# A change to a kernel

A Trainium2 kernel in Tile. Each change is traced through the code before it is run; then its result is given, and at the end why.

## The inputs

From the reference program:

~~~python
D_MODEL = 1024
BATCH = 1
SEQ = 256
DEPTH = 1
GLA_HEADS = 4
GLA_DK = 128
GLA_DV = 256
GLA_RANK = 16
GLA_TAU = 16.0
GLA_CHUNK = 64
GLA_QK = GLA_HEADS * GLA_DK
GLA_V = GLA_HEADS * GLA_DV
SGU_GROUPS = 8
SGU_CH = D_MODEL // SGU_GROUPS
SGU_W = SGU_GROUPS * SGU_CH
SGU_CHUNK = 128
PEER_HEADS = 8
PEER_NKEYS = 128
PEER_NEXP = PEER_NKEYS * PEER_NKEYS
PEER_DQ = 256
PEER_TOPK = 16
PEER_BLOCK = 128
EPS = 1e-6
IN_SIZES = (GLA_QK, GLA_QK, GLA_V, GLA_V, GLA_RANK, SGU_W, SGU_W, D_MODEL, D_MODEL)
IN_WIDTH = sum(IN_SIZES)
IN_SPLITS = [int(s) for s in np.cumsum(IN_SIZES)[:-1]]
DEPTH_2 = 2
GRID_W = 64
CTX_LEN = 256
ROPE_THETA = 10000.0
Q_BLOCK = 128
MLA_HEADS = 4
MLA_Q_RANK = 256
MLA_KV_RANK = 128
MLA_NOPE = 64
MLA_ROPE = 32
MLA_V = 64
DIFF_HEADS = 4
DIFF_QK = 32
DIFF_V = 2 * DIFF_QK
GQA_HEADS = 8
GQA_KV_HEADS = 2
GQA_DIM = 64
GQA_GROUP = GQA_HEADS // GQA_KV_HEADS
MIX_WIDTH = MLA_HEADS * MLA_V + DIFF_HEADS * DIFF_V + GQA_HEADS * GQA_DIM
def setup_inputs(seed=0):
    out = dict(first_inputs(seed))
    for name, value in second_inputs(seed + 1).items():
        if name != "x":
            out[name + "_2"] = value
    return out
def setup_inputs(seed=0):
    import zlib
    import numpy as np
    out = dict(_drawn_inputs(seed))
    spreads = {}
    factors = {'b_ada': 4.124,
     'norm1_w': 8.0,
     'w_alpha_up': 2.741,
     'b_alpha': 8.0,
     'gla_norm_w': 8.0,
     'sgu_ln_w': 8.0,
     'sgu_ln_b': 8.0,
     'sgu_b': 8.0,
     'norm2_w': 8.0,
     'peer_w_q': 8.0,
     'peer_keys1': 8.0,
     'peer_keys2': 8.0,
     'peer_down': 8.0,
     'peer_up': 8.0,
     'final_norm_w': 2.899,
     'g_attn_pre_2': 2.919,
     'g_mla_q_2': 8.0,
     'g_mla_kv_2': 6.572,
     'lambda_q2_2': 4.18,
     'lambda_k2_2': 7.059,
     'g_diff_sub_2': 24.616,
     'g_gqa_q_2': 8.0,
     'g_gqa_k_2': 8.0,
     'g_ffn_post_2': 2.893,
     'g_attn_post_2': 4.615,
     'lambda_q1_2': 8.0,
     'lambda_k1_2': 8.0}
    for name, (base, spread) in spreads.items():
        noise = np.random.default_rng([zlib.crc32(name.encode()), seed]).standard_normal(out[name].shape)
        drawn = base * np.exp(spread * noise) if base else spread * noise
        out[name] = __import__('jax').numpy.asarray(drawn.astype(out[name].dtype))
    for name, factor in factors.items():
        out[name] = (out[name] * factor).astype(out[name].dtype)
    return out
~~~

## The kernel

This version passes the check below. Parts that the changes do not touch are left out, as marked.

~~~python
import math
from contextlib import ExitStack
import numpy as np
import concourse.bass as bass
import concourse.tile as tile
from concourse import mybir
from concourse._compat import with_exitstack
F32 = mybir.dt.float32
F32R = mybir.dt.float32r
I32 = mybir.dt.int32
BF16 = mybir.dt.bfloat16
U32 = mybir.dt.uint32
# ... lines 13 to 16 left out
P = 128
T = 256
D = 1024
KD = 8
EPS = 1e-6
FFN = 2816
U = 1024
NFT = FFN // 128
MLA_SCALE = 1.0 / math.sqrt(96)
DIFF_SCALE = 1.0 / math.sqrt(32)
GQA_SCALE = 1.0 / math.sqrt(64)
# ... lines 28 to 37 left out
               ("apre", 16), ("apost", 16), ("fpre", 16), ("fpost", 16), ("sgu_b", 8)])
_layout(ROWS, [("gla", 1024), ("lnw", 1024), ("lnb", 1024), ("fin", 1024)]
        + [(f"{n}{l}", w) for l in range(2) for n, w in
           (("mq", 256), ("mkv", 128), ("dsub", 64), ("gq", 64), ("gk", 64),
            ("lq1", 32), ("lk1", 32), ("lq2", 32), ("lk2", 32))])
_layout(CST, [("ident", 128), ("tri", 128), ("iota", 16),
              ("cs", 64), ("ss", 64), ("cl", 128), ("sl", 128)])
def drain(g):
    for _ in g:
        pass
def merge(*gens):
    live = [[0.0, i, g] for i, g in enumerate(gens)]
    while live:
        e = min(live)
        try:
# ... lines 53 to 58 stand in the diff
def chain(*gens):
    for g in gens:
        yield from g
class Kern:
    def __init__(self, ctx, tc, a):
        self.tc, self.nc, self.a, self.ctx = tc, tc.nc, a, ctx
        self.dbg = a.get("_dbg")
    def dump(self, name, ap):
        if self.dbg is not None and name in self.dbg:
            self.nc.sync.dma_start(out=self.dbg[name], in_=ap)
    def dump2(self, name, ts):
        if self.dbg is not None and name in self.dbg:
            for t in range(2):
                self.nc.sync.dma_start(out=self.dbg[name][:, t, :], in_=ts[t])
    def pool(self, ctx, name, bufs=1, **kw):
        p = ctx.enter_context(self.tc.tile_pool(name=name, bufs=bufs, **kw))
        if DBG_POOLS is not None:
            DBG_POOLS.append((name, p))
        return p
    def setup(self):
        nc, a = self.nc, self.a
        self.per = self.pool(self.ctx, "per")
        self.small = self.pool(self.ctx, "small", 4)
        self.raw = self.pool(self.ctx, "raw", 4)
        self.rowp = self.pool(self.ctx, "rowp", 2)
        self.ps = self.pool(self.ctx, "ps", 4, space=PSUM)
        self.acc = self.pool(self.ctx, "acc", 4, space=PSUM)
        per = self.per
        self.xt = per.tile([P, 2, D], F32, name="xt")
        self.cvec = per.tile([P, KD, 3], F32, name="cvec")
# ... lines 89 to 91 left out
        for t in range(2):
            nc.sync.dma_start(out=self.xt[:, t, :], in_=a["x"][t * P:(t + 1) * P, :])
# ... lines 94 to 98 left out
        th = self.small.tile([P, KD, 3], F32, tag="cv", name="cvt")
        self.sil = per.tile([P, KD, 3], F32, name="sil")
        nc.scalar.activation(th, self.cvec, AF.Tanh, scale=0.5)
        nc.vector.scalar_tensor_tensor(self.sil, th, 1.0, self.cvec, op0=ALU.add, op1=ALU.mult)
        self.lhs1 = per.tile([P, KD, 32], F32, name="lhs1")
        self.lhs2 = per.tile([P, KD, 32], F32, name="lhs2")
# ... lines 105 to 119 left out
    def load(self, src, n=U):
        t = self.raw.tile([P, U], F32, tag="raw", name="raw")
        self.nc.sync.dma_start(out=t[:, :n], in_=src)
        return t
    def weight(self, src, n, split):
        nc = self.nc
        raw = self.load(src, n)
# ... lines 127 to 139 left out
    def sl(op, f):
# ... lines 141 to 145 left out
    def pst(self, shape, name="ps"):
        return self._ps(self.ps, shape, "ps", name)
# ... lines 148 to 158 left out
    def act_acc(self, name="acc"):
        return self.acc.tile([P, 512], F32, tag="acc", name=name)
    def ada_group(self, w, g, lhs, nv, mod, bias):
        nc = self.nc
        ps = self.pst([P, 512], "ada")
# ... lines 164 to 217 left out
    def operand(self, pool, shape, tag, split, bufs=None):
        kw = {} if bufs is None else {"bufs": bufs}
        if split:
            return (pool.tile(shape, F32R, tag=tag + "h", name=tag + "h", **kw),
                    pool.tile(shape, F32R, tag=tag + "l", name=tag + "l", **kw))
        return (pool.tile(shape, F32, tag=tag, name=tag, **kw),)
    def put(self, op, f, src, scale=1.0):
        nc = self.nc
        if scale == 1.0:
            nc.scalar.copy(f(op[0]), src)
        else:
            nc.scalar.activation(f(op[0]), src, AF.Copy, scale=scale)
        if len(op) == 2:
            if scale == 1.0:
                nc.vector.tensor_sub(f(op[1]), src, f(op[0]).bitcast(F32))
            else:
                nc.vector.scalar_tensor_tensor(f(op[1]), src, scale, f(op[0]).bitcast(F32),
                                               op0=ALU.mult, op1=ALU.subtract)
    def norm_T(self, x, s_col, b_col, op, name):
# ... lines 237 to 244 left out
        for kp in range(4):
# ... lines 246 to 250 left out
            for q in range(2):
                k = 2 * kp + q
                nc.scalar.activation(op[0][:, k, :], ps[:, q, :], AF.Identity,
                                     scale=s_col[:, k:k + 1], bias=b_col[:, k:k + 1])
                if len(op) == 2:
                    tmp = self.scratch()[:, :T]
# ... lines 257 to 260 left out
    def tok_T(self, xtok, op, scale=1.0):
# ... lines 262 to 270 left out
    def tok_block(self, op, src, N, split, pool=None, tag=None):
        pss = [self._ps(self.ps if pool is None else pool, [P, N], "ps" if tag is None else tag, f"blk{t}") for t in range(2)]
        nu = 4
        for u in range(nu):
            w = self.weight(src[u], 2 * N, split)
            wv = self.sl(w, lambda z: z[:, :2 * N].rearrange("p (k n) -> p k n", k=2))
            for t in range(2):
                for k in range(2):
                    kk = u * 2 + k
                    self.mm(pss[t], self.pairs(self.sl(op, lambda z: z[:, kk, t * P:(t + 1) * P]),
                                               self.sl(wv, lambda z: z[:, k, :])),
                            kk == 0, kk == KD - 1)
            yield (2.6 if split else 3.4) * N / 512
        self.blk = pss
    def block1(self):
        nc, a = self.nc, self.a
        with ExitStack() as cs:
            self.hilo = self.pool(cs, "hiloA", 3)
            A = self.pool(cs, "A", 17)
            self.scratch = lambda: A.tile([P, D], F32, tag="b4", name="scr")
            self.h2 = self.peer.tile([P, 2, D], F32, name="h2")
            drain(self.ada_group(a["w_ada"], 0, self.lhs1, 1, self.mod1, self.col("b_ada")))
# ... lines 293 to 295 left out
            hT = self.operand(A, [P, KD, T], "hT", True, bufs=1)
            drain(self.norm_T(self.xt, s1, m[:, 0:8], hT, "n1"))
# ... lines 298 to 305 left out
            drain(self.tok_T(lambda t: self.mg[t], mT, 0.5))
            for b in range(2):
                drain(self.tok_block(mT, a["w1b"][12 + b], 512, True))
                for t in range(2):
                    sl = slice(b * 512, (b + 1) * 512)
                    tmp = self.scratch()[:, :512]
# ... lines 312 to 320 left out
    def proj1(self, A, hT):
        nc, a = self.nc, self.a
        w1 = a["w1b"]
        split = True
# ... lines 325 to 342 left out
        ps = self.pst([P, T], "alr")
# ... lines 344 to 397 left out
        for b in range(2):
            blk = yield from block(b)
# ... lines 400 to 403 left out
        for b in range(2):
            blk = yield from block(2 + b)
# ... lines 406 to 412 left out
        for b in range(2):
            blk = yield from block(4 + b)
# ... lines 415 to 417 left out
        for b in range(2):
            blk = yield from block(6 + b)
# ... lines 420 to 422 left out
        for b in range(2):
            blk = yield from block(8 + b)
            for t in range(2):
                th = self.scratch()[:, :512]
                nc.scalar.activation(th, blk[t], AF.Tanh, scale=0.5)
                sl = slice(b * 512, (b + 1) * 512)
                nc.vector.scalar_tensor_tensor(o[t][:, sl], th, 1.0, o[t][:, sl], op0=ALU.add, op1=ALU.mult)
        for b in range(2):
            blk = yield from block(10 + b)
            for t in range(2):
                th = self.scratch()[:, :512]
                nc.scalar.activation(th, blk[t], AF.Tanh, scale=0.5)
                sl = slice(b * 512, (b + 1) * 512)
# ... lines 436 to 529 left out
    def topk(self, A):
        nc, a = self.nc, self.a
        hT = self.operand(A, [P, KD, T], "hT", True)
# ... lines 533 to 537 left out
        self.slots = []
        for h in range(8):
# ... lines 540 to 548 left out
            for t in range(2):
# ... lines 550 to 552 left out
                sc = A.tile([P, 2, P], F32, tag="sc", name="sc", bufs=4)
# ... lines 554 to 595 left out
        nc.vector.tensor_tensor(oh, oh, vif.unsqueeze(2).to_broadcast([P, 2, 16, 16]), op=ALU.mult)
# ... lines 597 to 652 left out
    def layer_consts(self, W, l):
# ... lines 654 to 664 left out
        pr = self.small.tile([P, 2, 32], F32, tag="lpr", name="lpr", bufs=1)
        for i in range(2):
            nc.vector.tensor_mul(pr[:, i, :], d[f"lq{i + 1}"], d[f"lk{i + 1}"])
        nc.vector.reduce_sum(lam, pr, axis=AX.X)
# ... lines 669 to 684 left out
    def w4(W, n):
        return W.tile([P, 1024], F32, tag="w4", name="w4", bufs=7)[:, :n]
    def rope(self, dst, src, H, hd, key, W):
        nc = self.nc
        half = hd // 2
        cs = self.c("cs" if key == "s" else "cl").rearrange("p (t d) -> p t d", t=2)
        sn = self.c("ss" if key == "s" else "sl").rearrange("p (t d) -> p t d", t=2)
        t2 = self.w4(W, 1024).rearrange("p (t d) -> p t d", t=2)[:, :, :H * hd].rearrange("p t (h d) -> p t h d", h=H)
        for t in range(2):
            nc.vector.tensor_tensor(t2[:, t, :, 0:half], src[:, t, :, half:hd],
                                    sn[:, t, 0:half].unsqueeze(1).to_broadcast([P, H, half]), op=ALU.mult)
            nc.vector.tensor_tensor(t2[:, t, :, half:hd], src[:, t, :, 0:half],
                                    sn[:, t, half:hd].unsqueeze(1).to_broadcast([P, H, half]), op=ALU.mult)
            nc.vector.tensor_tensor(src[:, t], src[:, t], cs[:, t, :].unsqueeze(1).to_broadcast([P, H, hd]), op=ALU.mult)
            for d, f in dst(t):
                nc.vector.tensor_tensor(d, f(src[:, t]), f(t2[:, t]), op=ALU.add)
    def transposed(self, srcs, rows):
        ps = self.pst([rows, len(srcs), P], "tr")
        for i, s in enumerate(srcs):
            self.nc.tensor.transpose(ps[:, i, :], s, self.ident)
        return ps
    def lowrank(self, W, src, n, g, tag):
        nc = self.nc
        ss = self.small.tile([P, 2], F32, tag="ss", name="ss")
        cn = self.w4(W, 512).rearrange("p (t d) -> p t d", t=2)
        for t in range(2):
            junk = self.rowp.tile([P, D], BF16, tag="junk", name="junk", bufs=1)
            nc.scalar.activation(junk[:, :n], src[:, t, :], AF.Square, accum_out=ss[:, t:t + 1])
        r = self.rstd(ss, 2, n, tag)
        for t in range(2):
            nc.vector.scalar_tensor_tensor(cn[:, t, :n], src[:, t, :], r[:, t:t + 1], g, op0=ALU.mult, op1=ALU.mult)
        nf = n // P
        ct = self.w4(W, 512).rearrange("p (t d) -> p t d", t=2)
        ps = self.pst([P, nf, 2, P], "lr")
        for f in range(nf):
            for t in range(2):
                nc.tensor.transpose(ps[:, f, t, :], cn[:, t, f * P:(f + 1) * P], self.ident)
        nc.scalar.copy(ct[:, :nf, :], ps.rearrange("p f t c -> p f (t c)"))
        return ct
    def gqa_norm(self, W, src, H, g, tag):
        nc = self.nc
        sq = self.w4(W, 1024).rearrange("p (t d) -> p t d", t=2)[:, :, :H * 64].rearrange("p t (h d) -> p t h d", h=H)
        rr = self.small.tile([P, 2 * H], F32, tag=f"rr{H}", name="rr", bufs=2)
        rv = rr.rearrange("p (t h) -> p t h", t=2)
        for t in range(2):
            nc.scalar.activation(sq[:, t], src[:, t], AF.Square)
            nc.vector.reduce_sum(rv[:, t, :], sq[:, t], axis=AX.X)
        self.rstd(rr, 2 * H, 64, tag)
        for t in range(2):
            nc.vector.tensor_tensor(src[:, t], src[:, t], g.unsqueeze(1).to_broadcast([P, H, 64]), op=ALU.mult)
            nc.vector.tensor_tensor(src[:, t], src[:, t], rv[:, t, :].unsqueeze(2).to_broadcast([P, H, 64]), op=ALU.mult)
    def stack(self, W, src, order):
        nc = self.nc
        s = self.w4(W, 768).rearrange("p (h x d) -> p h x d", h=8, x=3)
        sr = s.bitcast(F32R)
        i = order.index("h")
        for x, o in enumerate(order):
            if o == "h":
# ... lines 743 to 859 stand in the diff
        for i, kT in enumerate(keys):
            self.mm(ps[:, i * T:(i + 1) * T], self.pairs(lhs, kT), True, True)
        st = self.small.tile([P, 2], F32, tag="sst", name="sst", bufs=12)
        nc.vector.tensor_reduce(st[:, 0:1], ps, axis=AX.X, op=ALU.max, negate=True)
        pr = self.Q.tile([P, nk * T], F32, tag="prob", name="prob", bufs=5)
        nc.scalar.activation(pr, ps, AF.Exp, bias=st[:, 0:1], accum_out=st[:, 1:2])
# ... lines 866 to 877 stand in the diff
        for j in range(2 * nk):
            nc.tensor.transpose(ps[:, j, :], pr[:, j * P:(j + 1) * P], self.ident)
        if eng:
            nc.scalar.copy(PT[:, :2 * nk, qt * P:(qt + 1) * P], ps)
        else:
            nc.vector.tensor_copy(PT[:, :2 * nk, qt * P:(qt + 1) * P], ps)
    def attn_diff(self, st, l, W, kvs, dd):
        nc, d = self.nc, st["d"]
        qdS = self.q["qdS"]
        nk = len(kvs)
        for h in range(4):
            PT = self.w4(W, 1024).rearrange("p (j q) -> p j q", j=4)
            rec = []
            for qt in range(2):
                qs = slice(qt * P, (qt + 1) * P)
                (p0, s0), (p1, s1) = [self.softmax(W, (qdS[:, 2 * h + s, qs],), [(k["kdS"][:, 2 * h + s, :],) for k in kvs], nk)
                                      for s in range(2)]
                c = self.small.tile([P, 2], F32, tag="nls", name="nls", bufs=6)
                nc.vector.reciprocal(c[:, 0:1], s1)
                nc.vector.scalar_tensor_tensor(c[:, 0:1], c[:, 0:1], s0, d["nlam"], op0=ALU.mult, op1=ALU.mult)
                nc.vector.reciprocal(c[:, 1:2], s0)
                nc.vector.scalar_tensor_tensor(p0, p1, c[:, 0:1], p0, op0=ALU.mult, op1=ALU.add)
                rec.append(c[:, 1:2])
                self.probT(p0, PT, qt, nk, True)
                yield 2.0
            po = self.pst([P, 2, 64], "pd")
            for qt in range(2):
                for j in range(2 * nk):
                    kv = kvs[j // 2]
                    nc.tensor.matmul(po[:, qt, :], PT[:, j, qt * P:(qt + 1) * P],
                                     kv["kB"][:, j % 2, h * 64:(h + 1) * 64], start=j == 0, stop=j == 2 * nk - 1)
                nc.vector.tensor_scalar(dd[:, qt, h, :], po[:, qt, :], rec[qt], None, op0=ALU.mult)
            yield 1.5
    def attn_pair(self, st, W, yT, tile_i, qf, kf, vf, kvs):
        nc = self.nc
        nk = len(kvs)
        PTs = []
        for i in range(2):
            PT = self.w4(W, 1024).rearrange("p (j q) -> p j q", j=4)
            PTs.append(PT)
            for qt in range(2):
                qs = slice(qt * P, (qt + 1) * P)
                pr, s = self.softmax(W, self.sl(qf(i), lambda z: z[:, qs]), [kf(k, i) for k in kvs], nk)
                r = self.small.tile([P, 1], F32, tag="rs", name="rs", bufs=6)
                nc.vector.reciprocal(r, s)
                self.scale_rows(pr, r, st, 2 * i + qt)
                self.probT(pr, PT, qt, nk, qt == 0)
                yield 2.0
        po = self.pst([P, T], "po")
        for j in range(2 * nk):
            for i in range(2):
                nc.tensor.matmul(po[64 * i:64 * i + 64, :], vf(kvs[j // 2], j % 2, i), PTs[i][:, j, :],
# ... lines 930 to 939 stand in the diff
        sqf = sq.rearrange("p t (h d) -> p t h d", h=4)
        for t in range(2):
            nc.scalar.activation(sqf[:, t], dd[:, t], AF.Square)
            nc.vector.reduce_sum(ss[:, 4 * t:4 * t + 4], sqf[:, t], axis=AX.X)
        self.rstd(ss, 8, 64, f"ds{l}")
        nc.vector.tensor_tensor(ddf, ddf, ss.unsqueeze(2).to_broadcast([P, 8, 64]), op=ALU.mult)
        nc.vector.tensor_tensor(ddf, ddf, d["dsub"].unsqueeze(1).to_broadcast([P, 8, 64]), op=ALU.mult)
        ps = self.pst([P, 2, 2, P], "ddT")
        for f in range(2):
            for t in range(2):
                nc.tensor.transpose(ps[:, f, t, :], dd[:, t, 2 * f:2 * f + 2, :].rearrange("p h d -> p (h d)"), self.ident)
        self.put(yT, lambda z: z[:, 2:4, :], ps.rearrange("p f t c -> p f (t c)"))
        qmT, qgT = self.q["qmT"], self.q["qgT"]
        for hp in range(2):
            yield from self.attn_pair(
                st, W, yT, hp, lambda i: self.sl(qmT, lambda z: z[:, 2 * hp + i, :]),
                lambda k, i: self.sl(k["kmT"], lambda z: z[:, 2 * hp + i, :]),
                lambda k, kt, i: k["vm"][:, kt, 2 * hp + i, :], kvs)
        for hp in range(4):
            g = hp // 2
            rw = slice(64 * g, 64 * g + 64)
            yield from self.attn_pair(
                st, W, yT, 4 + hp, lambda i: self.sl(qgT, lambda z: z[rw, (2 * hp + i) % 4, :]),
                lambda k, i: self.sl(k["kgT"], lambda z: z[rw, 0, :]),
                lambda k, kt, i: k["kB"][:, kt, 384 + 64 * g:384 + 64 * g + 64], kvs)
# ... lines 965 to 983 stand in the diff
        x = st["x"]
        st["d"] = self.layer_consts(W, l)
        cc = self.attn_cols(st, l)
# ... lines 987 to 1006 stand in the diff
            yield from self.tok_block(yT, a["w2o"][l, b], 512, split, self.acc, "acc")
            for t in range(2):
                banks[t][b] = self.blk[t]
        self.post(x, banks, gv, "pa")
        self.dump(f"{st['n']}a{l}", x)
        yield 3.0
        fT = self.operand(W, [P, KD, T], "bT", split)
        yield from self.norm_T(x, cc[:, 2, :], m[:, 24:32], fT, "f")
        gv = self.bcast_row(self.scratch(), cc[:, 3, :])
        banks = [[self.act_acc(f"f{t}{b}") for b in range(2)] for t in range(2)]
        with ExitStack() as fs:
            F = self.pool(fs, f"F{st['n']}{l}")
            outer = self.hilo
            if split:
                self.hilo = self.pool(fs, f"hiloF{l}", 5)
            for ft in range(NFT):
                ps = self.pst([P, 2, T], "gu")
                for g in range(2):
                    w = self.weight(a["wgu"][l, ft, g], U, split)
                    wv = self.sl(w, lambda z: z.rearrange("p (k n) -> p k n", k=8))
                    for k in range(KD):
                        self.mm(ps[:, g, :], self.pairs(self.sl(wv, lambda z: z[:, k, :]),
                                                        self.sl(fT, lambda z: z[:, k, :])), k == 0, k == KD - 1)
                th = F.tile([P, T], F32, tag="fth", name="fth", bufs=2)
                nc.scalar.activation(th, ps[:, 0, :], AF.Tanh, scale=0.5)
                nc.vector.scalar_tensor_tensor(th, th, 1.0, ps[:, 0, :], op0=ALU.add, op1=ALU.mult)
                hid = self.operand(F, [P, T], "hid", split, bufs=3)
                if split:
                    h32 = F.tile([P, T], F32, tag="h32", name="h32", bufs=2)
                    nc.vector.scalar_tensor_tensor(h32, th, 0.5, ps[:, 1, :], op0=ALU.mult, op1=ALU.mult)
                    nc.scalar.copy(hid[0], h32)
# ... lines 1038 to 1040 left out
                yield 5.1 if split else 6.8
                wd = self.weight(a["wd"][l, ft], U, split)
                for t in range(2):
                    for b in range(2):
                        self.mm(banks[t][b], self.pairs(self.sl(hid, lambda z: z[:, t * P:(t + 1) * P]),
                                                        self.sl(wd, lambda z: z[:, b * 512:(b + 1) * 512])),
                                ft == 0, ft == NFT - 1)
                yield 2.6 if split else 3.4
            self.hilo = outer
        self.post(x, banks, gv, "pf")
        self.dump(f"{st['n']}{l}", x)
        yield 3.0
    def run(self):
        nc, a = self.nc, self.a
        self.setup()
        self.b2 = self.pool(self.ctx, "b2")
        def ada2(l):
            return chain(*[self.ada_group(a["w_ada2"][l], g, self.lhs2, 2, self.mod2[l], self.col("b_ada2", 48 * l, 48))
                           for g in range(3)])
        with ExitStack() as cs:
            self.peer = self.pool(cs, "peer")
            self.block1()
            self.ring = self.pool(cs, "ring", 7)
            self.dot = self.ring.tile([P, 2, P], F32, name="dot", bufs=1)
            with ExitStack() as ts:
                self.hilo = self.pool(ts, "hiloT", 3)
                A = self.pool(ts, "T")
                self.scratch = lambda: A.tile([P, D], F32, tag="scr", name="scr", bufs=2)
                merge(self.topk(A), slow(ada2(0), 4.0))
            B = self.pool(cs, "B")
# ... lines 1071 to 1077 stand in the diff
                sc["x"] = cx
                nc.sync.dma_start(out=cx, in_=a["ctx"].rearrange("(t p) d -> p t d", t=2))
                yield from self.layer(sc, 0, W, self.b2)
                yield from ada2(1)
                yield from self.layer(sc, 1, W, self.b2, only_kv=True)
            merge(self.peer_gen(), ctx_gen())
        with ExitStack() as cs:
# ... lines 1085 to 1091 stand in the diff
                    drain(self.layer(sx, l, W, KVx))
            for t in range(2):
                nc.sync.dma_start(out=a["out"][t * P:(t + 1) * P, :], in_=self.xt[:, t, :])
@with_exitstack
def body(ctx, tc, a):
    Kern(ctx, tc, a).run()
def _rope_tables():
    f = np.float32
    t = np.arange(T)
    row, col = (t // 64).astype(f), (t % 64).astype(f)
    out = []
    for rot in (32, 64):
        q = rot // 4
        inv = (f(10000.0) ** (-np.arange(q, dtype=f) / f(q))).astype(f)
        ang = np.concatenate([row[:, None] * inv, col[:, None] * inv], axis=1).astype(f)
        c, s = np.cos(ang).astype(f), np.sin(ang).astype(f)
        for z in (np.concatenate([c, c], 1), np.concatenate([-s, s], 1)):
            out.append(z.reshape(2, P, rot).transpose(1, 0, 2).reshape(P, 2 * rot))
    return out
def _constants():
# ... lines 1112 to 1114 left out
    same = (i[:, None] // 64) == (i[None, :] // 64)
# ... lines 1116 to 1118 left out
    msk = np.stack([low & same, low], 1).astype(np.int32)
# ... lines 1120 to 1122 left out
def _units(w):
    p = _pk(w)
    return np.stack([p[:, 2 * u:2 * u + 2].reshape(P, -1) for u in range(4)])
def _col(v):
    return v.reshape(-1, P).T
def _layout_inputs(i):
# ... lines 1129 to 1132 left out
    r["cvec"] = np.stack([_col(i["c"][0]), _col(i["c_2"][0]), _col(i["c_ctx_2"])], 2)
# ... lines 1134 to 1161 left out
    for l in range(2):
        w = i["w_in_2"][l]
        q_a, ckv, dq, dk, dv, gq, gk, gv = (w[:, s:e] for s, e in (
# ... lines 1165 to 1196 left out
~~~

## The check

Each version is built for the chip and then run in the instruction-level simulator with its race detector on. The run must end, and the outputs must be finite and agree with the reference within bounds. A version can fail by a data race, a semaphore race, a deadlock, NaN or inf, wrong values, a read of memory that it has not written, or a refusal by the build. The simulator fills memory that was never written with NaN and refuses most reads of bytes that still belong to an earlier tile. Tile gives a tile its slot at its first write; tiles of one tag take their slots in the order in which the code first writes them, while other ready work may be reordered; a deadlock over slots is found when the kernel is built. The race detector takes semaphore waits and drains, with what follows from them, as order. Queue order serves between TensorE's matmuls and transposes, except in the row-tile case below; on another engine it does not order a compute instruction's write after an earlier compute instruction's read, whatever the distance. It also counts as data races, when nothing orders them, two engines on one PSUM bank and 32-partition quadrant, reads included; two matmuls from different row tiles of one tiling mode into one bank and quadrant; and two Pool instructions in which different Q7 cores both read or both write the same 16 partitions, the cores being counted from each operand's start partition. A wait on an engine's compute instruction covers its earlier compute instructions. Most reads of SBUF or PSUM bytes last written under another tensor's name are refused, padding included.

## Change 1, to the kernel above

~~~diff
--- before.py
+++ after.py
@@ -53,6 +53,18 @@
             e[0] += next(e[2])
         except StopIteration:
             live.remove(e)
+def together(*gens):
+    live = [[0.0, i, g] for i, g in enumerate(gens)]
+    now = 0.0
+    while live:
+        e = min(live)
+        if e[0] > now:
+            yield e[0] - now
+            now = e[0]
+        try:
+            e[0] += next(e[2])
+        except StopIteration:
+            live.remove(e)
 def slow(g, f):
     for y in g:
         yield y * f
@@ -743,117 +755,144 @@
                 nc.scalar.copy(sr[:, :, x, :], src)
         nc.vector.tensor_sub(sr[:, :, order.index("l"), :], src, s[:, :, i, :])
         return s
-    def kv_tok(self, st, l, W, K, op):
-        nc, a, d = self.nc, self.a, st["d"]
+    def project(self, op, src, N, split, dst):
+        yield from self.tok_block(op, src, N, split, self.acc, "acc")
+        dst.append(self.blk)
+    def keys_diff(self, st, K, kA, kd, n):
+        nc = self.nc
+        if st["rope"]:
+            self.rope(lambda t: [(kd[:, t], lambda z: z)], kd, 8, 32, "s", self.W)
+            yield 1.0
+        kdS = K.tile([96, 8, T], F32R, tag=f"kdS{n}", name=f"kdS{n}")
+        for t in range(2):
+            yield from self.stack_T(kd[:, t], "hlh", kdS, t)
+        return kdS
+    def stack_T(self, src, order, dst, t):
+        s = self.stack(self.W, src, order)
+        yield 0.6
+        for b in range(2):
+            ps = self.transposed([s[:, 4 * b + i].rearrange("p x d -> p (x d)") for i in range(4)], 96)
+            self.nc.scalar.copy(dst[:, 4 * b:4 * b + 4, t * P:(t + 1) * P], ps)
+        yield 1.0
+    def kv_gen(self, st, l, K, op, proj):
+        nc, a, d, W = self.nc, self.a, st["d"], self.W
+        split, rope, n = st["split"], st["rope"], st["n"]
+        kv = st[f"kv{l}"] = {}
+        kA = W.tile([P, 2, 160], F32, tag="kA", name="kA", bufs=1)
+        kd = self.w4(W, 512).rearrange("p (t h d) -> p t h d", t=2, h=8)
+        kB = kv["kB"] = K.tile([P, 2, 512], F32, tag=f"kB{n}", name=f"kB{n}")
+        vm = kv["vm"] = K.tile([P, 2, 4, 64], F32, tag=f"vm{n}", name=f"vm{n}")
+        yield from self.tok_block(op, a["w2a"][l], 416, split, self.acc, "acc")
+        for t in range(2):
+            nc.scalar.copy(kd[:, t], self.blk[t][:, 160:416].rearrange("p (h d) -> p h d", h=8))
+            nc.scalar.copy(kA[:, t, :], self.blk[t][:, 0:160])
+        def diff():
+            kv["kdS"] = yield from self.keys_diff(st, K, kA, kd, n)
+        yield from together(proj[0], diff())
+        def mla():
+            ct = self.lowrank(W, kA[:, :, 0:128], 128, d["mkv"], f"kv{l}")
+            wkvb = self.load(a["wkvb"][l], 512)[:, :512]
+            yield 2.0
+            km = self.w4(W, 768).rearrange("p (t h d) -> p t h d", t=2, h=4)
+            for t in range(2):
+                ps = self.pst([P, 512], "kvb")
+                nc.tensor.matmul(ps, ct[:, 0, t * P:(t + 1) * P], wkvb, start=True, stop=True)
+                pv = ps.rearrange("p (h x d) -> p h x d", h=4, x=2)
+                nc.scalar.copy(km[:, t, :, 0:64], pv[:, :, 0, :])
+                nc.scalar.copy(vm[:, t, :, :], pv[:, :, 1, :])
+            kpe = kA[:, :, 128:160].unsqueeze(2)
+            if rope:
+                self.rope(lambda t: [(kpe[:, t], lambda z: z)], kpe, 1, 32, "s", W)
+            for t in range(2):
+                nc.vector.tensor_copy(km[:, t, :, 64:96], kpe[:, t].to_broadcast([P, 4, 32]))
+            yield 2.0
+            kv["kmT"] = kmT = self.operand(K, [96, 4, T], f"kmT{n}", True)
+            for t in range(2):
+                self.put(kmT, lambda z: z[:, :, t * P:(t + 1) * P],
+                         self.transposed([km[:, t, h, :] for h in range(4)], 96))
+            yield 1.5
+        def gqa():
+            gk = kB[:, :, 256:384].rearrange("p t (h d) -> p t h d", h=2)
+            self.gqa_norm(W, gk, 2, d["gk"], f"gk{l}")
+            yield 1.0
+            if rope:
+                self.rope(lambda t: [(gk[:, t], lambda z: z)], gk, 2, 64, "l", W)
+                yield 1.0
+            kv["kgT"] = kgT = self.operand(K, [P, 1, T], f"kgT{n}", True)
+            self.put(kgT, lambda z: z[:, 0, :].rearrange("p (t c) -> p t c", t=2),
+                     self.transposed([kB[:, t, 256:384] for t in range(2)], P))
+            yield 1.0
+        def projB():
+            yield from self.tok_block(op, a["w2b"][l], 512, split, self.acc, "acc")
+            for t in range(2):
+                nc.scalar.copy(kB[:, t, :], self.blk[t])
+        yield from together(projB(), proj[1])
+        yield from together(proj[2], mla())
+        self.late = gqa
+    def q_gens(self, st, l, Q, op):
+        nc, a, d, W = self.nc, self.a, st["d"], self.W
         split, rope = st["split"], st["rope"]
-        kA = self.w4(W, 832).rearrange("p (t d) -> p t d", t=2)
-        n = f"{st['n']}{l}"
-        kB = K.tile([P, 2, 512], F32, name=f"kB{n}")
-        keep = st["keep"]
-        km = (K.tile([P, 768], F32, name=f"km{n}") if keep else self.w4(W, 768)).rearrange("p (t h d) -> p t h d", t=2, h=4)
-        vm = K.tile([P, 2, 4, 64], F32, name=f"vm{n}")
-        kd = (K.tile([P, 512], F32, name=f"kd{n}") if keep else self.w4(W, 512)).rearrange("p (t h d) -> p t h d", t=2, h=8)
-        yield from self.tok_block(op, a["w2a"][l], 416, split)
-        for t in range(2):
-            nc.scalar.copy(kA[:, t, 0:160], self.blk[t][:, 0:160])
-            nc.scalar.copy(kd[:, t], self.blk[t][:, 160:416].rearrange("p (h d) -> p h d", h=8))
-        yield from self.tok_block(op, a["w2b"][l], 512, split)
-        for t in range(2):
-            nc.scalar.copy(kB[:, t, :], self.blk[t])
-        if rope:
-            self.rope(lambda t: [(kd[:, t], lambda z: z)], kd, 8, 32, "s", W)
-        ct = self.lowrank(W, kA[:, :, 0:128], 128, d["mkv"], f"kv{l}")
-        wkvb = self.load(a["wkvb"][l], 512)[:, :512]
-        yield 2.0
-        for t in range(2):
-            ps = self.pst([P, 512], "kvb")
-            nc.tensor.matmul(ps, ct[:, 0, t * P:(t + 1) * P], wkvb, start=True, stop=True)
-            pv = ps.rearrange("p (h x d) -> p h x d", h=4, x=2)
-            nc.scalar.copy(km[:, t, :, 0:64], pv[:, :, 0, :])
-            nc.scalar.copy(vm[:, t, :, :], pv[:, :, 1, :])
-        kpe = kA[:, :, 128:160].unsqueeze(2)
-        if rope:
-            self.rope(lambda t: [(kpe[:, t], lambda z: z)], kpe, 1, 32, "s", W)
-        for t in range(2):
-            nc.vector.tensor_copy(km[:, t, :, 64:96], kpe[:, t].to_broadcast([P, 4, 32]))
-        gk = kB[:, :, 256:384].rearrange("p t (h d) -> p t h d", h=2)
-        self.gqa_norm(W, gk, 2, d["gk"], f"gk{l}")
-        if rope:
-            self.rope(lambda t: [(gk[:, t], lambda z: z)], gk, 2, 64, "l", W)
-        yield 2.0
-        st[f"kv{l}"] = dict(kB=kB, km=km, vm=vm, kd=kd)
-    def kv_T(self, kv, W, K, n):
-        nc = self.nc
-        kmT = self.operand(K, [96, 4, T], f"kmT{n}", True)
-        kdS = K.tile([96, 8, T], F32R, name=f"kdS{n}")
-        kgT = self.operand(K, [P, 1, T], f"kgT{n}", True)
-        for t in range(2):
-            ts = slice(t * P, (t + 1) * P)
-            s = self.stack(W, kv["kd"][:, t], "hlh")
-            for b in range(2):
-                ps = self.transposed([s[:, 4 * b + i].rearrange("p x d -> p (x d)") for i in range(4)], 96)
-                nc.scalar.copy(kdS[:, 4 * b:4 * b + 4, ts], ps)
-            self.put(kmT, lambda z: z[:, :, ts], self.transposed([kv["km"][:, t, h, :] for h in range(4)], 96))
-            self.put(kgT, lambda z: z[:, :, ts], self.transposed([kv["kB"][:, t, 256:384]], P))
+        q = self.q = {}
+        qA = Q.tile([P, 2, 512], F32, name="qA")
+        qB = Q.tile([P, 2, 512], F32, name="qB")
+        dq = qA[:, :, 256:512].rearrange("p t (h d) -> p t h d", h=8)
+        def projA():
+            yield from self.tok_block(op, a["w2c"][l, 0], 512, split, self.acc, "acc")
+            for t in range(2):
+                nc.scalar.activation(qA[:, t, 256:512], self.blk[t][:, 256:512], AF.Copy, scale=DIFF_SCALE)
+                nc.scalar.copy(qA[:, t, 0:256], self.blk[t][:, 0:256])
+        def diff():
+            if rope:
+                self.rope(lambda t: [(dq[:, t], lambda z: z)], dq, 8, 32, "s", W)
+                yield 1.0
+            q["qdS"] = Q.tile([96, 8, T], F32R, name="qdS")
+            for t in range(2):
+                yield from self.stack_T(dq[:, t], "hhl", q["qdS"], t)
+        def projB():
+            yield from self.tok_block(op, a["w2c"][l, 1], 512, split, self.acc, "acc")
+            for t in range(2):
+                nc.scalar.copy(qB[:, t, :], self.blk[t])
+        def mla():
+            ct = self.lowrank(W, qA[:, :, 0:256], 256, d["mq"], f"q{l}")
+            wqb = self.load(a["wqb"][l].rearrange("p k n -> p (k n)"), 768)[:, :768].rearrange("p (k n) -> p k n", k=2)
             yield 2.0
-        kv.update(kmT=kmT, kdS=kdS, kgT=kgT)
-    def q_part(self, st, l, W, Q, op):
-        nc, a, d = self.nc, self.a, st["d"]
-        split, rope = st["split"], st["rope"]
-        qA = self.w4(W, 1024).rearrange("p (t d) -> p t d", t=2)
-        qB = self.w4(W, 1024).rearrange("p (t d) -> p t d", t=2)
-        yield from self.tok_block(op, a["w2c"][l, 0], 512, split)
-        dq = qA[:, :, 256:512].rearrange("p t (h d) -> p t h d", h=8)
-        for t in range(2):
-            nc.scalar.copy(qA[:, t, 0:256], self.blk[t][:, 0:256])
-            nc.scalar.activation(qA[:, t, 256:512], self.blk[t][:, 256:512], AF.Copy, scale=DIFF_SCALE)
-        if rope:
-            self.rope(lambda t: [(dq[:, t], lambda z: z)], dq, 8, 32, "s", W)
-        qdS = Q.tile([96, 8, T], F32R, name="qdS")
-        for t in range(2):
-            s = self.stack(W, dq[:, t], "hhl")
-            for b in range(2):
-                ps = self.transposed([s[:, 4 * b + i].rearrange("p x d -> p (x d)") for i in range(4)], 96)
-                nc.scalar.copy(qdS[:, 4 * b:4 * b + 4, t * P:(t + 1) * P], ps)
-        self.q = dict(qdS=qdS)
-        yield from self.tok_block(op, a["w2c"][l, 1], 512, split)
-        for t in range(2):
-            nc.scalar.copy(qB[:, t, :], self.blk[t])
-        ct = self.lowrank(W, qA[:, :, 0:256], 256, d["mq"], f"q{l}")
-        yield 2.0
-        wqb = self.load(a["wqb"][l].rearrange("p k n -> p (k n)"), 768)[:, :768].rearrange("p (k n) -> p k n", k=2)
-        qm = self.w4(W, 768).rearrange("p (t h d) -> p t h d", t=2, h=4)
-        for t in range(2):
-            ps = self.pst([P, 384], "qb")
-            for f in range(2):
-                nc.tensor.matmul(ps, ct[:, f, t * P:(t + 1) * P], wqb[:, f, :], start=f == 0, stop=f == 1)
-            nc.scalar.activation(qm[:, t], ps.rearrange("p (h d) -> p h d", h=4), AF.Copy, scale=MLA_SCALE)
-        if rope:
-            qpe = qm[:, :, :, 64:96]
-            self.rope(lambda t: [(qpe[:, t], lambda z: z)], qpe, 4, 32, "s", W)
-        qmT = self.operand(Q, [96, 4, T], "qmT", True)
-        for t in range(2):
-            self.put(qmT, lambda z: z[:, :, t * P:(t + 1) * P], self.transposed([qm[:, t, h, :] for h in range(4)], 96))
-        yield 2.0
-        gq = qB.rearrange("p t (h d) -> p t h d", h=8)
-        g = self.small.tile([P, 64], F32, tag="gqs", name="gqs", bufs=1)
-        nc.vector.tensor_scalar(g, d["gq"], GQA_SCALE, None, op0=ALU.mult)
-        self.gqa_norm(W, gq, 8, g, f"gq{l}")
-        qg = self.w4(W, 1024).rearrange("p (t a k d) -> p t a k d", t=2, a=4, k=2)
-        def halves(k):
-            return lambda z: z[:, 4 * k:4 * k + 4, :]
-        if rope:
-            self.rope(lambda t: [(qg[:, t, :, k, :], halves(k)) for k in range(2)], gq, 8, 64, "l", W)
-        else:
-            for t in range(2):
-                for k in range(2):
-                    nc.vector.tensor_copy(qg[:, t, :, k, :], gq[:, t, 4 * k:4 * k + 4, :])
-        qgT = self.operand(Q, [P, 4, T], "qgT", True)
-        for t in range(2):
-            self.put(qgT, lambda z: z[:, :, t * P:(t + 1) * P],
-                     self.transposed([qg[:, t, i].rearrange("p k d -> p (k d)") for i in range(4)], P))
-        yield 2.0
-        self.q.update(qmT=qmT, qgT=qgT)
+            qm = self.w4(W, 768).rearrange("p (t h d) -> p t h d", t=2, h=4)
+            for t in range(2):
+                ps = self.pst([P, 384], "qb")
+                for f in range(2):
+                    nc.tensor.matmul(ps, ct[:, f, t * P:(t + 1) * P], wqb[:, f, :], start=f == 0, stop=f == 1)
+                nc.scalar.activation(qm[:, t], ps.rearrange("p (h d) -> p h d", h=4), AF.Copy, scale=MLA_SCALE)
+            yield 2.0
+            if rope:
+                qpe = qm[:, :, :, 64:96]
+                self.rope(lambda t: [(qpe[:, t], lambda z: z)], qpe, 4, 32, "s", W)
+                yield 1.0
+            q["qmT"] = qmT = self.operand(Q, [96, 4, T], "qmT", True)
+            for t in range(2):
+                self.put(qmT, lambda z: z[:, :, t * P:(t + 1) * P], self.transposed([qm[:, t, h, :] for h in range(4)], 96))
+            yield 2.0
+        def gqa():
+            gq = qB.rearrange("p t (h d) -> p t h d", h=8)
+            g = self.small.tile([P, 64], F32, tag="gqs", name="gqs", bufs=1)
+            nc.vector.tensor_scalar(g, d["gq"], GQA_SCALE, None, op0=ALU.mult)
+            self.gqa_norm(W, gq, 8, g, f"gq{l}")
+            yield 3.0
+            qg = self.w4(W, 1024).rearrange("p (t a k d) -> p t a k d", t=2, a=4, k=2)
+            def halves(k):
+                return lambda z: z[:, 4 * k:4 * k + 4, :]
+            if rope:
+                self.rope(lambda t: [(qg[:, t, :, k, :], halves(k)) for k in range(2)], gq, 8, 64, "l", W)
+                yield 3.0
+            else:
+                for t in range(2):
+                    for k in range(2):
+                        nc.vector.tensor_copy(qg[:, t, :, k, :], gq[:, t, 4 * k:4 * k + 4, :])
+            q["qgT"] = qgT = self.operand(Q, [P, 4, T], "qgT", True)
+            for t in range(2):
+                self.put(qgT, lambda z: z[:, :, t * P:(t + 1) * P],
+                         self.transposed([qg[:, t, i].rearrange("p k d -> p (k d)") for i in range(4)], P))
+            yield 2.0
+        return projA, diff, projB, mla, gqa
     def softmax(self, W, lhs, keys, nk):
         nc = self.nc
         ps = self._ps(self.acc, [P, nk * T], "acc", "S")
@@ -866,12 +905,10 @@
         return pr, st[:, 1:2]
     def scale_rows(self, x, r, st, i):
         nc = self.nc
-        if not st["split"]:
+        if not st["split"] or i % 2:
             nc.scalar.activation(x, x, AF.Copy, scale=r)
-        elif i == 0:
+        else:
             nc.vector.tensor_scalar(x, x, r, None, op0=ALU.mult)
-        else:
-            nc.gpsimd.tensor_scalar(x, x, r, None, op0=ALU.mult)
     def probT(self, pr, PT, qt, nk, eng):
         nc = self.nc
         ps = self.pst([P, 2 * nk, P], "PT")
@@ -930,10 +967,10 @@
                                  start=j == 0, stop=j == 2 * nk - 1)
         self.put(yT, lambda z: z[:, tile_i, :], po)
         yield 2.0
-    def attention(self, st, l, W, kvs, yT):
+    def attention(self, st, l, W, kvs, yT, beside):
         nc, d = self.nc, st["d"]
         dd = self.Q.tile([P, 2, 4, 64], F32, tag="dd", name="dd", bufs=1)
-        yield from self.attn_diff(st, l, W, kvs, dd)
+        yield from together(self.attn_diff(st, l, W, kvs, dd), beside)
         sq = self.w4(W, 512).rearrange("p (t d) -> p t d", t=2)
         ss = self.small.tile([P, 8], F32, tag="ssd", name="ssd", bufs=2)
         ddf = dd.rearrange("p t h d -> p (t h) d")
@@ -965,19 +1002,18 @@
     def post(self, x, banks, gv, name):
         nc = self.nc
         ss = self.small.tile([P, 2, 2], F32, tag="ssp", name="ssp", bufs=2)
+        tmp = [self.scratch() for t in range(2)]
         for t in range(2):
             for b in range(2):
+                sl = slice(b * 512, (b + 1) * 512)
                 junk = self.rowp.tile([P, D], BF16, tag="junk", name="junk", bufs=1)
                 nc.scalar.activation(junk[:, :512], banks[t][b], AF.Square, accum_out=ss[:, t, b:b + 1])
+                nc.vector.tensor_mul(tmp[t][:, sl], banks[t][b], gv[:, sl])
         r = self.small.tile([P, 2], F32, tag="ss", name="ss")
         nc.vector.tensor_add(r, ss[:, :, 0], ss[:, :, 1])
         self.rstd(r, 2, D, name)
         for t in range(2):
-            for b in range(2):
-                sl = slice(b * 512, (b + 1) * 512)
-                tmp = self.scratch()[:, :512]
-                nc.vector.scalar_tensor_tensor(tmp, banks[t][b], r[:, t:t + 1], gv[:, sl], op0=ALU.mult, op1=ALU.mult)
-                nc.gpsimd.tensor_add(x[:, t, sl], x[:, t, sl], tmp)
+            nc.vector.scalar_tensor_tensor(x[:, t, :], tmp[t], r[:, t:t + 1], x[:, t, :], op0=ALU.mult, op1=ALU.add)
     def layer(self, st, l, W, K, only_kv=False):
         nc, a = self.nc, self.a
         split = st["split"]
@@ -987,20 +1023,19 @@
         m = self.mod2[l][:, st["v"], :]
         hT = self.operand(W, [P, KD, T], "bT", split)
         yield from self.norm_T(x, cc[:, 0, :], m[:, 0:8], hT, "b")
-        yield from self.kv_tok(st, l, W, K, hT)
+        self.W = W
         if only_kv:
+            nothing = [iter(())] * 3
+            yield from self.kv_gen(st, l, K, hT, nothing)
+            yield from self.late()
             return
         with ExitStack() as qs:
             Q = self.Q = self.pool(qs, f"Q{st['n']}{l}")
-            KT = self.pool(qs, f"KT{st['n']}{l}")
-            yield from self.kv_T(st[f"kv{l}"], W, KT, "s")
-            kvs = [st[f"kv{l}"]]
-            if "other" in st:
-                kvs.append(dict(st["other"][f"kv{l}"]))
-                yield from self.kv_T(kvs[1], W, KT, "o")
-            yield from self.q_part(st, l, W, Q, hT)
+            pA, diff, pB, mla, gqa = self.q_gens(st, l, Q, hT)
+            yield from self.kv_gen(st, l, K, hT, [pA(), diff(), pB()])
+            kvs = [st[f"kv{l}"]] + ([st["other"][f"kv{l}"]] if "other" in st else [])
             yT = self.operand(W, [P, KD, T], "bT", split)
-            yield from self.attention(st, l, W, kvs, yT)
+            yield from self.attention(st, l, W, kvs, yT, chain(mla(), self.late(), gqa()))
         gv = self.bcast_row(self.scratch(), cc[:, 1, :])
         banks = [[None, None], [None, None]]
         for b in range(2):
@@ -1071,7 +1106,7 @@
             W = self.pool(cs, "Wc", 1)
             self.scratch = lambda: self.w4(W, D)
             self.hilo = None
-            self.sc = dict(n="xc", v=1, split=False, rope=False, keep=True)
+            self.sc = dict(n="xc", v=1, split=False, rope=False)
             def ctx_gen():
                 cx = B.tile([P, 2, D], F32, name="cx")
                 sc = self.sc
@@ -1085,7 +1120,7 @@
             W = self.pool(cs, "Wx")
             self.scratch = lambda: self.w4(W, D)
             self.hilo = self.pool(cs, "hiloC", 3)
-            sx = dict(n="x", x=self.xt, v=0, split=True, rope=True, keep=False, other=self.sc)
+            sx = dict(n="x", x=self.xt, v=0, split=True, rope=True, other=self.sc)
             for l in range(2):
                 with ExitStack() as ks:
                     KVx = self.pool(ks, f"KVx{l}")
~~~

### Trace

1. The hunks in order.
 - `together` is added: a time-ordered interleave that yields.
 - `kv_tok`, `kv_T` and `q_part` give way to `project`, `keys_diff`, `stack_T`, `kv_gen` and `q_gens`. Projections move from `ps` to `acc`. New or changed tags in K are `kB{n}`, `vm{n}`, `kdS{n}`, `kmT{n}h/l` and `kgT{n}h/l`, and `kA` in W.
 - `scale_rows` loses its GpSimd branch.
 - `attention` runs `beside` together with `attn_diff`.
 - `post` multiplies the banks by `gv` first, then updates `x` in one VectorE op per t.
 - `layer` drops pool `KT` and calls the new generators.
 - `sc` and `sx` lose `keep`.

2. `together`: entries are `[time, i, g]`, and i is unique, so `min` never compares generators. With `nothing = [iter(())] * 3`, `next` raises StopIteration and the entry is removed. The first member of each pair has i = 0 and starts first. `diff()` in `kv_gen` stores its return value through `yield from`, and the wrapper ends normally. Nothing breaks here.

3. Can `self.blk` be overwritten between its assignment and its use? `tok_block` sets `self.blk = pss` after its last yield, and `projA`, both `projB` and `kv_gen` read it before any further yield. Its readers therefore see their own pair.

4. `acc` slots: the pool has 4, and each `tok_block` takes 2. The first block of `kv_gen` is copied out at once into `kd` and `kA`. `projA` takes 2, then kv `projB` 2, then q `projB` 2, each evacuated straight after. The other members of each pair (`diff`, `mla`) use `ps`. In attention, `softmax` takes one `acc` at a time while `mla`, `late` and `gqa` use `ps`. No pile-up of `acc` appears.

5. `w4`, 7 slots: on the x side `attn_diff` holds one PT, while the chained `beside` holds at most `cn`, `ct`, `qm` and `t2`, or `sq`, `qg` and `t2`. In `kv_gen`, `kd` is live with `t2` and `s`, then `cn`, `ct`, `km`, `t2`. That stays at or under 7. `post` holds `gv` and two `tmp`, so 3.

6. `scale_rows` with a split stream: i = 0, 2 go to VectorE and 1, 3 to ScalarE, both legal on SBUF. In `post`, `tensor_mul(tmp[t][:, sl], banks[t][b], gv[:, sl])` has one PSUM input. All 1024 columns of `tmp[t]` are written by b = 0, 1 before the full-width read. The same bank is read by ScalarE and by VectorE, and the Trainium skill's PSUM page says Tile serializes nothing by itself in hardware; it is Tile's bank-level tracking that orders that pair.

7. Correction to step 6: the hardware half belongs to the skill page (reads against reads collide too). The ordering comes from Tile's tracking of same-bank accesses by two engines within one tensor. The conclusion stands.

8. Now the K tags. The removed code had `n = f"{st['n']}{l}"` and `K.tile([P, 2, 512], F32, name=f"kB{n}")`, so ctx layer 0 and layer 1 had `kBxc0` and `kBxc1`, two slots. The new code has `split, rope, n = st["split"], st["rope"], st["n"]` and `tag=f"kB{n}"`. For the context stream `self.sc = dict(n="xc", ...)`, and `ctx_gen`, fully printed, changes only `sc["x"]`. Both layers therefore use tag `kBxc`. The same holds for `vmxc`, `kdSxc`, `kmTxch`, `kmTxcl`, `kgTxch` and `kgTxcl`.

9. Which pool holds them? `self.layer(sc, 0, W, self.b2)` and `self.layer(sc, 1, W, self.b2, only_kv=True)` both pass `self.b2`, made by `self.pool(self.ctx, "b2")` with `bufs=1`. No tile call there gives `bufs`, and `operand` with `bufs=None` adds none. One slot per tag serves two tiles.

10. On the x side, `sx` has n = "x", and each l gets a fresh `KVx{l}` pool inside `ExitStack() as ks`. There the tags without l do no harm.

11. When does the layer 0 tile of `kBxc` end its life? x layer 0 builds `kvs = [st["kv0"]] + [st["other"]["kv0"]]`. `attn_diff` reads `k["kdS"]` and `kv["kB"][:, j % 2, ...]` for j = 2, 3 from that second entry; `attn_pair` reads `kmT`, `vm`, `kgT` and `kB` from it. Those reads stand in the code after `merge(self.peer_gen(), ctx_gen())`, hence after all of ctx layer 1. A tile's release depends on all its accessors, so the slot frees only after x layer 0's attention.

12. Run the slots. ctx layer 0: `kBxc` #0 takes slot 0 at the `nc.scalar.copy(kB[:, t, :], self.blk[t])`. ctx layer 1: `kBxc` #1 is first written by the same line and needs slot 0, which is held until x layer 0's last `attn_pair`.

13. Could x layer 0 simply be scheduled ahead, so that the wait ends? ctx layer 1's `late` runs `gqa`: `self.transposed([kB[:, t, 256:384] ...], P)` takes a `ps` tile from the shared pool of 4, first written by a transpose that reads `kB` #1. Every later `ps` tile, x layer 0's `probT` and `po` among them, must be first written after it, since tiles of one tag are first written in code order. That transpose waits for `kB` #1, which waits for slot 0, which waits for x layer 0's reads of `kB` #0 behind `po`. The circle is closed. Tag `rr2` in `small` orders ctx `gqa_norm` before x `gqa_norm` in the same way.

14. A second circle is closed by `kdSxc`: ctx layer 1's `stack_T` writes `kdSxc` #1 from a `ps` tile that cannot be released until that copy runs, while `kdSxc` #0 is read by the x `softmax`. It is met even earlier in code order.

15. Might the reads instead find overwritten values? The slot is not handed over before release, so wrong data is not reached; the scheduler runs out of ready work first. The sequence is fixed in the trace and holds on every schedule. The forecast is a deadlock over the one-slot `xc` tags in `b2`, found when the kernel is built.

Verdict before the run: it deadlocks (chance of passing: 3 in 100).

### Result

The version deadlocked.

~~~text
DeadlockException: Deadlock detected!
Tile kdSxc_7827 (needed by I-7837, InstTensorCopy from kernel.py::775) is waiting for a slot of tag 'kdSxc' (without tag= or offset=, a tile's tag is its name) of pool 'b2' (bufs=1); all of that tag's slots are held by kdSxc_4051.
Tile kBxc_7755 (needed by I-7946, InstTensorCopy from kernel.py::828) is waiting for a slot of tag 'kBxc' (without tag= or offset=, a tile's tag is its name) of pool 'b2' (bufs=1); all of that tag's slots are held by kBxc_3969.
Tile lr_7959 (needed by I-7960, InstMatmult from kernel.py::733) is waiting for a slot of tag 'ps' of pool 'ps' (bufs=4); all of that tag's slots are held by tr_7832, tr_7838, tr_7858, tr_7864.
Tile raw_8857 (needed by I-8858, InstDMACopy from kernel.py::134) is waiting for a slot of tag 'raw' (without tag= or offset=, a tile's tag is its name) of pool 'raw' (bufs=4); all of that tag's slots are held by raw_7963, raw_8803, raw_8821, raw_8839.
If the tiles on a line above must be live at the same time, raise bufs= for their tag or give some of them another tag.
  line 1228, in kernel: with tile.TileContext(nc) as tc:
~~~

## Trying a fix

Steps 8 to 14 already found this: kdSxc_7827 and kBxc_7755 are the layer 1 tiles, kdSxc_4051 and kBxc_3969 the layer 0 tiles holding the only slots in b2. The waits of lr_7959 and raw_8857 likely queue behind them. A repair can give each layer its own tag.

~~~diff
--- before.py
+++ after.py
@@ -777,5 +777,5 @@
     def kv_gen(self, st, l, K, op, proj):
         nc, a, d, W = self.nc, self.a, st["d"], self.W
-        split, rope, n = st["split"], st["rope"], st["n"]
+        split, rope, n = st["split"], st["rope"], f"{st['n']}{l}"
         kv = st[f"kv{l}"] = {}
         kA = W.tile([P, 2, 160], F32, tag="kA", name="kA", bufs=1)
~~~

All seven key and value tags take n, so the one line gives both context layers their own slots, while the x pools stay the same size. Layer 1 then waits for no read by x layer 0. The risk is SBUF: one layer takes 4096 + 2048 + 8192 + 8192 + 2048 = 24576 bytes per partition, so b2 holds 49152 for both, and left-out pools decide the fit. No second slot circle shows in the printed code. Chance of passing: 66 in 100.

The patched version was refused by the build.

~~~text
ValueError: Not enough space for pool "Qxc0" with 39 kb per partition, max_allocated=0 in MemoryType.SB. There was 30.875 kb per partition left
  Pool allocated at kernel.py:86
  line 1229, in kernel: body(tc, a)
~~~

### A second try, on top of the first

The run shows that the first patch fell short: the refusal came in body, before the slots could be judged. Qxc0 needs qA and qB 8, qdS 8, qmT 8, qgT 8, dd 2 and five prob tiles of 1, which is 39 KB; 30.875 was left, because b2 had grown from 24 to 48. Layer 1 keys need not coexist with layer 0 keys. Run context layer 1 after x layer 0 and one slot serves both. The input cx must then outlive peer, so it moves from B to b2. Context layer 1 gets its own short-lived pool Wk. The x keys are used only inside attention, so they go into Q, which closes before F opens. With prob at four slots, the printed x pools stay below those of the passing kernel.

~~~diff
--- before.py
+++ after.py
@@ -777,5 +777,5 @@
     def kv_gen(self, st, l, K, op, proj):
         nc, a, d, W = self.nc, self.a, st["d"], self.W
-        split, rope, n = st["split"], st["rope"], f"{st['n']}{l}"
+        split, rope, n = st["split"], st["rope"], st["n"]
         kv = st[f"kv{l}"] = {}
         kA = W.tile([P, 2, 160], F32, tag="kA", name="kA", bufs=1)
@@ -901,5 +901,5 @@
         st = self.small.tile([P, 2], F32, tag="sst", name="sst", bufs=12)
         nc.vector.tensor_reduce(st[:, 0:1], ps, axis=AX.X, op=ALU.max, negate=True)
-        pr = self.Q.tile([P, nk * T], F32, tag="prob", name="prob", bufs=5)
+        pr = self.Q.tile([P, nk * T], F32, tag="prob", name="prob", bufs=4)
         nc.scalar.activation(pr, ps, AF.Exp, bias=st[:, 0:1], accum_out=st[:, 1:2])
         return pr, st[:, 1:2]
@@ -1033,5 +1033,5 @@
             Q = self.Q = self.pool(qs, f"Q{st['n']}{l}")
             pA, diff, pB, mla, gqa = self.q_gens(st, l, Q, hT)
-            yield from self.kv_gen(st, l, K, hT, [pA(), diff(), pB()])
+            yield from self.kv_gen(st, l, Q if K is None else K, hT, [pA(), diff(), pB()])
             kvs = [st[f"kv{l}"]] + ([st["other"][f"kv{l}"]] if "other" in st else [])
             yT = self.operand(W, [P, KD, T], "bT", split)
@@ -1103,5 +1103,4 @@
                 self.scratch = lambda: A.tile([P, D], F32, tag="scr", name="scr", bufs=2)
                 merge(self.topk(A), slow(ada2(0), 4.0))
-            B = self.pool(cs, "B")
             W = self.pool(cs, "Wc", 1)
             self.scratch = lambda: self.w4(W, D)
@@ -1109,5 +1108,5 @@
             self.sc = dict(n="xc", v=1, split=False, rope=False)
             def ctx_gen():
-                cx = B.tile([P, 2, D], F32, name="cx")
+                cx = self.b2.tile([P, 2, D], F32, name="cx")
                 sc = self.sc
                 sc["x"] = cx
@@ -1115,5 +1114,4 @@
                 yield from self.layer(sc, 0, W, self.b2)
                 yield from ada2(1)
-                yield from self.layer(sc, 1, W, self.b2, only_kv=True)
             merge(self.peer_gen(), ctx_gen())
         with ExitStack() as cs:
@@ -1123,7 +1121,9 @@
             sx = dict(n="x", x=self.xt, v=0, split=True, rope=True, other=self.sc)
             for l in range(2):
-                with ExitStack() as ks:
-                    KVx = self.pool(ks, f"KVx{l}")
-                    drain(self.layer(sx, l, W, KVx))
+                if l:
+                    with ExitStack() as ks:
+                        Wk = self.pool(ks, "Wk")
+                        drain(self.layer(self.sc, 1, Wk, self.b2, only_kv=True))
+                drain(self.layer(sx, l, W, None))
             for t in range(2):
                 nc.sync.dma_start(out=a["out"][t * P:(t + 1) * P, :], in_=self.xt[:, t, :])
~~~

Context layer 1 now first writes its b2 tiles after the last x layer 0 read in program order, so the circle is open. In x attention b2 takes 32768, Q with keys 67584 and kA 1280, in all 101632 bytes; the passing kernel took 102400. The Qxc0 room returns to 54.875 KB. Risks are left-out lines that tie constants to a pool, and a fault in the new interleaving that the deadlock hid. Chance of passing: 77 in 100.

The patched version passed the check.

The pass confirms that context layer 1, placed after x layer 0, can reuse the one-slot tags in `b2`; the patched version was not run on a chip. It cures the fault. It gives up the overlap of that layer with `peer_gen`. No run tested the `Q` or `prob` hunk alone. "The printed x pools stay below" holds in attention, not while `F` is open: there `b2` and `kA` take 34048 bytes, against 28672 for `b2` and `KVx` before.

## Why change 1 failed

Two rules meet here. Tile releases a slot only after all accessors of its tile, as step 11 says, and the check states that one tag's tiles are first written in code order. The old kernel was protected by names carrying l and by transposed keys built in `KT` during the x layer. The first try met a third rule: pools open at one time must fit together in a partition.

On a chip. The build stops while the instructions are being ordered, so no program exists and nothing reaches a chip.

The trace in hindsight. The forecast was right. Steps 8 to 14 decided it: one tag, one slot, the reader behind the next writer, and a shared PSUM tag that keeps that reader from running first. Step 14's circle through `kdSxc` is the one the message shows first, and its four held `tr` tiles match 2 t times 2 b. Step 13's circle through `kB` is real as a wait, since `kBxc_7755` is listed, but `ps` is already full at `lr_7959`, before `late` is reached.

Step 6 is false in "Tile serializes nothing by itself in hardware": the PSUM page says that the hardware does not arbitrate, while Tile's tracker serializes same-bank pairs of two engines. Step 7 put that right.

The change's own build stopped at the deadlock and so left the counts of `w4` and `acc` in steps 4 and 5 open. The patched version passed with those slot counts unchanged, though with context layer 1 drawing the `w4` tiles of its `kv_gen` and `late` from `Wk`.

To carry over. When a change drops the layer index from a tile's tag and so leaves it fewer slots than live tiles, list the last reader of the first layer's tile and see whether it stands in the code before the second layer's first write. If it stands after, it can still run first, unless it needs something that waits on that write, such as a tile of a shared PSUM tag; then the build deadlocks. Before giving each layer its own tag instead, add up the pools that are open together.
